# A change to a kernel

A Trainium2 kernel in Tile for eight cores. Each change is traced through the code before it is run; then its result is given, and at the end why.

## The inputs

From the reference program:

~~~python
D_MODEL = 1024
BATCH = 1
SEQ = 256
DEPTH = 2
N_MIXERS = 2
N_GDN_LAYERS = (DEPTH + 1) // 2
N_SB_LAYERS = DEPTH // 2
GDN_HEAD_DIM = 128
GDN_QK_HEADS = D_MODEL // 128
GDN_V_HEADS = 2 * GDN_QK_HEADS
GDN_KEY_DIM = GDN_QK_HEADS * GDN_HEAD_DIM
GDN_VAL_DIM = GDN_V_HEADS * GDN_HEAD_DIM
GDN_CONV_K = 4
GDN_CONV_DIM = 2 * GDN_KEY_DIM + GDN_VAL_DIM
GDN_IN_DIM = GDN_CONV_DIM + GDN_VAL_DIM + 2 * GDN_V_HEADS
GDN_CHUNK = 64
SB_HEAD_DIM = 128
SB_HEADS = D_MODEL // SB_HEAD_DIM
SB_DIM = SB_HEADS * SB_HEAD_DIM
SB_BLOCK = 128
FF_DIM = 7 * D_MODEL // 2
N_EXPERTS = 8
TOP_K = 2
DEEPNORM_ALPHA = (2.0 * DEPTH) ** 0.25
DEEPNORM_BETA = (8.0 * DEPTH) ** -0.25
LN_EPS = 1e-5
RMS_EPS = 1e-6
kernel_name = 'hybrid_gdn_stickbreak_moe_deepnorm'
~~~

The reference program's inputs, by name, type and shape, before any split over the cores:

~~~text
x: bfloat16 [1, 256, 1024]
gdn_w_in: bfloat16 [1, 1024, 6176]
gdn_conv_w: bfloat16 [1, 4, 4096]
gdn_a_log: bfloat16 [1, 16]
gdn_dt_bias: bfloat16 [1, 16]
gdn_norm_w: bfloat16 [1, 128]
gdn_w_out: bfloat16 [1, 2048, 1024]
sb_w_in: bfloat16 [1, 1024, 3072]
sb_w_out: bfloat16 [1, 1024, 1024]
ffn_w_gate: bfloat16 [1, 1024, 3584]
ffn_w_up: bfloat16 [1, 1024, 3584]
ffn_w_down: bfloat16 [1, 3584, 1024]
moe_router: bfloat16 [1, 1024, 8]
moe_w_gate: bfloat16 [1, 8, 1024, 3584]
moe_w_up: bfloat16 [1, 8, 1024, 3584]
moe_w_down: bfloat16 [1, 8, 3584, 1024]
ln_g: bfloat16 [2, 2, 1024]
ln_b: bfloat16 [2, 2, 1024]
~~~

## The kernel

This version passes the check below. Parts that the changes do not touch are left out, as marked.

~~~python
from contextlib import ExitStack
import ml_dtypes
import numpy as np
import concourse.bass as bass
import concourse.tile as tile
from concourse import mybir
ALL = ("core_a", "core_b", "hbm")
GROUPS = [list(range(8))]
BF = mybir.dt.bfloat16
F32 = mybir.dt.float32
I32 = mybir.dt.int32
ACT = mybir.ActivationFunctionType
OP = mybir.AluOpType
ALPHA = 4.0 ** 0.25
LN_EPS = 1e-5
RMS_EPS = 1e-6
CAP = 128
CAP2 = 128
SLOT = 24576
LNEXP, SILU = "natural_log_exp_and_others", "silu_and_others"
def input_shard_spec():
    return {
        "ffn_w_gate": (None, None, ALL),
        "ffn_w_up": (None, None, ALL),
        "ffn_w_down": (None, ALL, None),
        "gdn_w_out": (None, ALL, None),
        "sb_w_out": (None, ALL, None),
        "moe_w_gate": (None, ALL, None, None),
        "moe_w_up": (None, ALL, None, None),
        "moe_w_down": (None, ALL, None, None),
    }
# ... lines 32 to 45 left out
    return np.concatenate([np.asarray(x, np.float64) for x in cols], axis=1).astype(ml_dtypes.bfloat16)
def kernel(tc: tile.TileContext, ins: dict, outs: list) -> None:
    nc = tc.nc
    out = outs[0]
    V, S, G, T = nc.vector, nc.scalar, nc.gpsimd, nc.tensor
# ... lines 51 to 55 left out
    with ExitStack() as st, ExitStack() as ph:
        cp = st.enter_context(tc.sbuf_pool(name="cp", bufs=1))
        wp = st.enter_context(tc.sbuf_pool(name="wp", bufs=1))
        cm = st.enter_context(tc.sbuf_pool(name="cm", bufs=1))
        ap_ = ph.enter_context(tc.sbuf_pool(name="ph_g", bufs=1))
        def phase(name):
            ph.close()
            return ph.enter_context(tc.sbuf_pool(name=f"ph_{name}", bufs=1, reuse_waits="tile"))
        ps = st.enter_context(tc.psum_pool(name="ps", bufs=8))
        def bank(shape, dt=F32, name="bk"):
            return ps.tile(shape, dt, name=name, tag="bk")
        def wtile(slot, off, shape, name):
            return wp.tile(shape, BF, name=name, offset=slot * SLOT + off)
        def table(name):
            i = S.preload_act_table_set(name)
            tc.keep_in_program_order(i)
            return i
        consts = cp.tile([128, 14 * 128], BF, name="consts")
        nc.sync.dma_start(out=consts[:, 0:512], in_=const_dram[:, 0:512])
        ident, ones, uincl, _, ustrict, nlincl, negm = (consts[:, 128 * n:128 * n + 128] for n in range(7))
# ... lines 76 to 84 left out
        wab = cp.tile([128, 8, 4], BF, name="wab")
        rows = cp.tile([1, 4], BF, name="rows")
        cwa = cp.tile([8, 128], BF, name="cwa")
        cwb = cp.tile([9, 128], BF, name="cwb")
# ... lines 89 to 92 left out
        G.dma_start(out=cwb[0:4], in_=cwd[:, bass.ds(pid_g * 256 + 2048, 128)])
        G.dma_start(out=cwb[4:8], in_=cwd[:, bass.ds(pid_g * 256 + 2176, 128)])
        G.dma_start(out=cwb[8:9], in_=ins["gdn_norm_w"][:, :])
# ... lines 96 to 103 left out
        lnr = cp.tile([64, 128], BF, name="lnr")
# ... lines 105 to 122 left out
        rt = cp.tile([128, 8, 8], BF, name="rt")
        def load_sb():
            nc.sync.dma_start(out=swk[:], in_=sw[:, :, bass.ds(pid_sp * 128 + 1024, 128)])
            nc.sync.dma_start(out=swq[:], in_=sw[:, :, bass.ds(pid_sp * 128, 128)])
            nc.sync.dma_start(out=swv[:], in_=sw[:, :, bass.ds(pid_sp * 128 + 2048, 128)])
            nc.sync.dma_start(out=swo[:], in_=ins["sb_w_out"][0])
            nc.sync.dma_start(out=rt[:], in_=ins["moe_router"][0].rearrange("(k p) e -> p k e", p=128))
# ... lines 130 to 134 left out
        def load_moe(i, part, gate=None):
            if part == 0:
                o = order[i] % 6
                mw[i] = (wtile(o, 0, [128, 8, 512], f"mg{i}"), wtile(o, 8192, [128, 8, 512], f"mu{i}"),
                         wtile(o, 16384, [128, 4, 1024], f"md{i}"))
            w, n = part // 2, 4 if part < 4 else 2
            ks = slice(n * (part % 2), n * (part % 2) + n)
            src = (mwg[:, :, i * 512:(i + 1) * 512], mwu[:, :, i * 512:(i + 1) * 512], mwd[:, 4 * i:4 * i + 4])[w]
            x = nc.sync.dma_start(out=mw[i][w][:, ks], in_=src[:, ks])
            if gate is not None:
                tc.add_manual_dep(x.ins, gate.ins.name, mybir.DependencyInfo(
                    mybir.DependencyClass.Sync, mybir.DependencyReason.DATA), reason="pace")
        def load_next(n, gate=None):
            for _ in range(n):
                load_moe(len(loaded) // 6, len(loaded) % 6, gate)
                loaded.append(gate)
        loaded = []
        epsr = cp.tile([128, 2], F32, name="epsr")
        V.memset(epsr[:, 0:1], RMS_EPS)
        V.memset(epsr[:, 1:2], LN_EPS)
        table(LNEXP)
        def rsqrt(dst, src, eps, scale=1.0):
            S.activation(dst, src, ACT.Ln, bias=epsr[:, eps:eps + 1], scale=scale)
            return S.activation(dst, dst, ACT.Exp, scale=-0.5)
        def silu(dst, src):
            return S.activation(dst, src, ACT.Silu)
        def warm(src, n):
            pw_ = bank([128, 512], F32, "warm")
            return [T.matmul(pw_[:, 0:src.shape[1]], src[:, 0:128], src, start=True, stop=True) for _ in range(n)]
        wz0 = wtile(3, 21504, [128, 512], "wz0")
        V.memset(wz0[:], 0.0)
        warm(wz0[:], 7)
        xT = wtile(3, 4096, [128, 8, 256], "xT")
        for t in range(2):
            pt = [bank([128, 4, 128], BF, "pt") for _ in range(2)]
            for k in range(8):
                T.transpose(pt[k // 4][:, k % 4], xr[:, t, k * 128:(k + 1) * 128], ident)
            V.tensor_copy(xT[:, 0:4, t * 128:(t + 1) * 128], pt[0][:])
            S.copy(xT[:, 4:8, t * 128:(t + 1) * 128], pt[1][:])
        pad = ap_.tile([128, 4, 259], BF, name="pad")
        G.memset(pad[:, :, 0:3], 0.0)
        cv = ap_.tile([128, 2, 256], F32, name="cv")
        se = ap_.tile([128, 2, 256], F32, name="se")
        vT = ap_.tile([128, 2, 256], BF, name="vT")
        convs = ((wk, 0), (wq, 0), (wv, 0), (wv, 128))
        cwt = cp.tile([128, 17], F32, name="cwt")
        diag = wtile(3, 17408, [128, 16, 128], "diag")
        def proj(n):
            w, o = convs[n]
            pp = bank([128, 256], F32, "pp")
            for k in range(8):
                T.matmul(pp[:], w[:, k, o:o + 128], xT[:, k], start=(k == 0), stop=(k == 7))
            S.copy(pad[:, n, 3:259], pp[:])
        def conv(n):
            pc = bank([128, 256], F32, "pc")
            for j in range(4):
                T.matmul(pc[:], diag[:, 4 * n + j], pad[:, n, j:j + 256], start=(j == 0), stop=(j == 3))
            return pc
        def silu_le(dst, src, tmp):
            S.activation(tmp, src, ACT.Exp, scale=-1.0)
            V.tensor_scalar(tmp, tmp, 1e18, None, OP.min)
            S.activation(tmp, tmp, ACT.Ln, bias=1.0)
            S.activation(tmp, tmp, ACT.Exp, scale=-1.0)
            V.tensor_tensor(dst, tmp, src, OP.mult)
        sq = ap_.tile([128, 2, 256], BF, name="sq")
        kq = ap_.tile([128, 2, 256], BF, name="kq")
        rn = ap_.tile([128, 2, 256], F32, name="rn")
        def l2norm(n):
            V.tensor_tensor(sq[:, n], cv[:, n], cv[:, n], OP.mult)
            pss = bank([128, 256], F32, "pss")
            T.matmul(pss[:], ones, sq[:, n], start=True, stop=True)
            rsqrt(rn[:, n], pss[:], 0)
            V.scalar_tensor_tensor(kq[:, n], cv[:, n], 1.0 if n == 0 else 128.0 ** -0.5, rn[:, n], OP.mult, OP.mult)
        def diags_of(eng, lo, hi):
            for n in range(lo, hi):
                eng.tensor_scalar(diag[:, n], ident, cwt[:, n:n + 1], None, OP.mult)
        vz = ap_.tile([128, 4, 256], F32, name="vz")
        zs = ap_.tile([128, 2, 256], F32, name="zs")
        def late_evac(n, src):
            V.tensor_scalar(vz[:, n], src, -43.0, None, OP.max)
        p1 = bank([128, 8], BF, "p1")
        T.transpose(p1[:], cwa[:], ident[0:8, 0:8])
        V.tensor_copy(cwt[:, 0:8], p1[:])
        proj(0)
# ... lines 219 to 222 left out
        hp = cp.tile([128, 4], F32, name="hp")
# ... lines 224 to 228 left out
        u = ap_.tile([128, 2, 4], F32, name="u")
        V.tensor_scalar(u[:, :, 0:2], pab[:, :, 0:2], -1.0, None, OP.mult)
        V.tensor_tensor(u[:, :, 2:4], pab[:, :, 2:4], hp[:, 2:4].unsqueeze(1).to_broadcast([128, 2, 2]), OP.add)
        nu = ap_.tile([128, 2, 4], F32, name="nu")
        V.scalar_tensor_tensor(nu[:], u[:], -1.0, u[:], OP.mult, OP.min)
        ea = cp.tile([128, 2], F32, name="ea")
        S.activation(ea[:], hp[:, 0:2], ACT.Exp)
        eu = ap_.tile([128, 2, 4], F32, name="eu")
        S.activation(eu[:], nu[:], ACT.Exp)
        lu = ap_.tile([128, 2, 4], F32, name="lu")
        S.activation(lu[:], eu[:], ACT.Ln, bias=1.0)
        sp = ap_.tile([128, 2, 4], F32, name="sp")
        V.scalar_tensor_tensor(sp[:], u[:], 0.0, lu[:], OP.max, OP.add)
        lnb = ap_.tile([128, 2, 2], F32, name="lnb")
        V.tensor_scalar(lnb[:], sp[:, :, 0:2], -1.0, None, OP.mult)
        g = ap_.tile([128, 2, 2], F32, name="g")
# ... lines 245 to 247 left out
        p1 = bank([128, 10], BF, "p1b")
        T.transpose(p1[:, 0:9], cwb[:], ident[0:9, 0:9])
        V.tensor_copy(cwt[:, 8:17], p1[:, 0:9])
        diags_of(G, 8, 16)
# ... lines 252 to 254 left out
        g2 = ap_.tile([128, 2, 2, 2], BF, name="g2")
# ... lines 256 to 260 left out
        for n in range(2):
            T.matmul(pgc[:, 1], uincl, g2[:, n, 1], start=(n == 0), stop=False)
            T.matmul(pgc[:, 1], ones, g2[:, n, 0], start=False, stop=(n == 1))
        gc = ap_.tile([128, 2, 2], F32, name="gc")
        V.tensor_copy(gc[:], pgc[:])
        pgr = [bank([128, 256], F32, "pgr") for _ in range(2)]
        urow = consts[:, 256:512]
        for h in range(2):
            gb = [[g2[:, n, t, h:h + 1].to_broadcast([128, 128]) for t in range(2)] for n in range(2)]
            for n in range(2):
                T.matmul(pgr[h][:], gb[n][0], urow, start=(n == 0), stop=False)
            for n in range(2):
                T.matmul(pgr[h][:, 128:256], gb[n][1], uincl, start=False, stop=(n == 1))
        dt_ = ap_.tile([128, 2, 384], F32, name="dt")
        lgc = ap_.tile([128, 2], F32, name="lgc")
# ... lines 276 to 282 left out
        lt = ap_.tile([128, 2, 384], BF, name="lt")
        at = ap_.tile([128, 2, 384], BF, name="at")
        lm = [wtile(3, 8192 + 1024 * n, [128, 2, 2, 128], f"lm{n}") for n in range(7)]
        mk = [consts[:, 896 + 128 * n:1024 + 128 * n].unsqueeze(1).to_broadcast([128, 2, 128]) for n in range(7)]
        chains = [(h, t) for h in range(2) for t in range(2)]
        xx = {}
        def diags(a, h):
            return a[:, h].rearrange("p (b c) -> p b c", c=128)[:, 0:3:2]
        def start_chain(h):
            V.tensor_tensor(lm[0][:, h], diags(lt, h), mk[0], OP.mult)
            for t in range(2):
                x0 = ap_.tile([128, 2, 128], BF, name=f"xx{h}{t}", bufs=2)
                V.tensor_tensor(x0[:, 1], lm[0][:, h, t], ident, OP.add)
                px = bank([128, 128], BF, "px0")
                T.transpose(px[:], x0[:, 1], ident)
                S.copy(x0[:, 0], px[:])
                xx[h, t] = x0
        def scores(n, dst):
            pkk = bank([128, 384], F32, "pkk")
            T.matmul(pkk[:, 0:256], kq[:, 0, 0:128], kq[:, n], start=True, stop=True)
            T.matmul(pkk[:, 256:384], kq[:, 0, 128:256], kq[:, n, 128:256], start=True, stop=True)
            for h in range(2):
                V.tensor_tensor(dst[:, h], pkk[:], dt_[:, h], OP.mult)
                if n == 0:
                    start_chain(h)
        proj(2)
        scores(0, lt)
        warm(kq[:, 0], 4)
        for n in range(1, 7):
            for h in range(2):
                (V if n < 3 else G).tensor_tensor(lm[n][:, h], diags(lt, h), mk[n], OP.mult)
        hown = cm.tile([128, 8, 32], F32, name="hown", bufs=2)
        lnt = cp.tile([128, 2, 4, 8], F32, name="lnt")
        V.tensor_copy(hown[:], xT[:, :, bass.ds(pid_v * 32, 32)])
        vr = ap_.tile([128, 2, 2, 128], BF, name="vr")
        pv = bank([128, 2, 2, 128], BF, "pv")
        def mm8(pp, w, o):
            for k in range(8):
                T.matmul(pp[:], w[:, k, o:o + 128], xT[:, k], start=(k == 0), stop=(k == 7))
                if k % 2:
                    yield
        def conv_y(n):
            pc = bank([128, 256], F32, "pc")
            for j in range(4):
                T.matmul(pc[:], diag[:, 4 * n + j], pad[:, n, j:j + 256], start=(j == 0), stop=(j == 3))
                if j == 1:
                    yield
            late_evac(n - 2, pc[:])
            yield
        def silu_y(n):
# ... lines 333 to 339 left out
            if n < 2:
                V.tensor_tensor(vT[:, n], tmp, vz[:, n], OP.mult)
            else:
                V.scalar_tensor_tensor(zs[:, n - 2], vz[:, n], cwt[:, 16:17], tmp, OP.mult, OP.mult)
            yield
        def z_y(h):
            pp = bank([128, 256], F32, "pz")
            yield from mm8(pp, wz, h * 128)
            late_evac(2 + h, pp[:])
            yield
        def filler():
# ... lines 351 to 375 left out
            for t in range(2):
                for h in range(2):
                    T.transpose(pv[:, t, h], vT[:, h, t * 128:(t + 1) * 128], ident)
                yield
            V.tensor_copy(vr[:], pv[:])
# ... lines 381 to 384 left out
        for lev in range(1, 7):
            for h, t in chains:
                x0 = xx[h, t]
                x1 = ap_.tile([128, 2, 128], BF, name=f"xx{h}{t}", bufs=2)
                pz = bank([128, 128], F32, "pzz")
                px = bank([128, 2, 128], F32, "px")
                Z = ap_.tile([128, 128], BF, name=f"Z{h}{t}", bufs=2)
                T.matmul(pz[:], lm[lev][:, h, t], x0[:, 0], start=True, stop=True)
                V.tensor_copy(Z[:], pz[:])
                if lev < 6:
                    T.matmul(px[:, 0], ident, x0[:, 0], start=True, stop=False)
                    T.matmul(px[:, 0], x0[:, 1], Z[:], start=False, stop=True)
                T.matmul(px[:, 1], ident, x0[:, 1], start=True, stop=False)
                T.matmul(px[:, 1], Z[:], x0[:, 1], start=False, stop=True)
                if lev < 6:
                    S.copy(x1[:], px[:])
                elif h == 0:
                    V.tensor_copy(x1[:, 1], px[:, 1])
                else:
                    S.copy(x1[:, 1], px[:, 1])
                xx[h, t] = x1
                for _ in range(2):
                    next(fill, None)
        for _ in fill:
            pass
        w_ = ap_.tile([128, 2, 2, 128], BF, name="w_")
        r1 = ap_.tile([128, 2, 128], BF, name="r1")
        osq = ap_.tile([128, 2, 256], BF, name="osq")
        orn = ap_.tile([128, 2, 256], F32, name="orn")
        og = ap_.tile([128, 2, 256], BF, name="og")
        def cp_(h, dst, src):
            (V.tensor_copy if h == 0 else S.copy)(dst, src)
        pw = [bank([128, 3, 128], F32, "pw") for h in range(2)]
        po = [bank([128, 256], F32, "po") for h in range(2)]
# ... lines 419 to 421 left out
        for _ in silu_y(3):
            pass
        for h in range(2):
            T.matmul(pw[h][:, 1], lt[:, h, 128:256], w_[:, 0, h], start=True, stop=True)
            V.tensor_tensor(r1[:, h], vr[:, 1, h], pw[h][:, 1], OP.subtract)
        for h in range(2):
            T.matmul(pw[h][:, 2], xx[h, 1][:, 1], r1[:, h], start=True, stop=True)
            cp_(h, w_[:, 1, h], pw[h][:, 2])
        for h in range(2):
            T.matmul(po[h][:], w_[:, 0, h], at[:, h, 0:256], start=True, stop=False)
            T.matmul(po[h][:, 128:256], w_[:, 1, h], at[:, h, 256:384], start=False, stop=True)
            S.activation(osq[:, h], po[h][:], ACT.Square)
            V.tensor_tensor(zs[:, h], po[h][:], zs[:, h], OP.mult)
        warm(kq[:, 0], 6)
        for h in range(2):
            pos_ = bank([128, 256], F32, "pos_")
            T.matmul(pos_[:], ones, osq[:, h], start=True, stop=True)
            rsqrt(orn[:, h], pos_[:], 0, scale=1.0 / 128)
            V.tensor_tensor(og[:, h], zs[:, h], orn[:, h], OP.mult)
        warm(kq[:, 0], 10)
        p2 = bank([128, 64], BF, "p2")
        T.transpose(p2[:], lnr[:], ident[0:64, 0:64])
        V.tensor_copy(lnt[:].rearrange("p a b c -> p (a b c)"), p2[:])
        G.tensor_copy(fm[:, :, 0:64], fg[:, :, 384:448])
        G.tensor_copy(fm[:, :, 64:128], fu[:, :, 384:448])
        def evac(i, dst, src):
            if i % 2 == 0:
                return V.tensor_copy(dst, src)
            return S.copy(dst, src)
        def out_half(half, lhs, rhs, nk, add=None):
            ysend = add or cm.tile([128, 8, 4, 32], BF, name="ys", bufs=2)
            for mm in range(4):
                py = bank([128, 256], F32, "py")
                for k in range(nk):
                    T.matmul(py[:], lhs(k, 4 * half + mm), rhs(k), start=(k == 0), stop=(k == nk - 1))
                dst = ysend[:, :, mm, :]
                src = py[:].rearrange("p (r t) -> p r t", r=8)
                if add:
                    V.tensor_tensor(dst, dst, src, OP.add)
                else:
                    evac(mm, dst, src)
            return ysend
        def send_half(name, half, ysend):
            rec = cm.tile([128, 8, 128], BF, name="rec", bufs=2)
            with tc.collective(replica_groups=GROUPS, shared_outs=[rec[:]], sems=1, stream=f"rs_{name}{half}") as cc:
                (s,) = cc.sems
                inc = cc.remote_dma_broadcast_einops(
                    rec[:], ysend[:].rearrange("p r m t -> p r (m t)"), remote_sem=s, rearrange="R P S F -> S P R F")
                cc.wait_inc(s, inc, acquire=[rec[:]])
            return rec
        def out_proj(name, lhs, rhs, nk):
            halves = []
            for half in range(2):
                ysend = out_half(half, lhs, rhs, nk)
                halves.append(send_half(name, half, ysend))
            warm(ysend[:].rearrange("p a b c -> p (a b c)")[:, 0:256], 3)
            return halves
        def reduce_ln(name, idx, recs, hown):
            y = cm.tile([128, 8, 32], F32, name="lny")
            yb = cm.tile([128, 8, 2, 32], BF, name="lnyb")
            pst = bank([128, 2, 32], F32, "pst")
            hf = [slice(0, 4), slice(4, 8)]
            gap = None
            psums = [bank([128, 4, 32], F32, "prs") for _ in range(2)]
            for half in range(2):
                for s_ in range(8):
                    m = T.matmul(psums[half][:].rearrange("p a b -> p (a b)"), ident, recs[half][:, s_], start=(s_ == 0), stop=(s_ == 7))
                    gap = gap or m
            if idx < 3:
                load_next(2, gap)
            for half in range(2):
                yh = y[:, hf[half]]
                V.scalar_tensor_tensor(yh, hown[:, hf[half]], ALPHA, psums[half][:], OP.mult, OP.add)
                S.copy(yb[:, hf[half], 0], yh)
                V.tensor_tensor(yb[:, hf[half], 1], yh, yh, OP.mult)
                for k in range(4 * half, 4 * half + 4):
                    T.matmul(pst[:], ones, yb[:, k], start=(k == 0), stop=(k == 7))
            st_ = cm.tile([128, 3, 32], F32, name="lnst")
            S.activation(st_[:, 1], pst[:, 0], ACT.Square, scale=1.0 / 32)
            var = V.tensor_tensor(st_[:, 2], pst[:, 1], st_[:, 1], OP.subtract)
            V.tensor_scalar(st_[:, 0], pst[:, 0], 1.0 / 1024, None, OP.mult)
            rsqrt(st_[:, 2], st_[:, 2], 1, scale=1.0 / 1024)
            if idx < 3:
                warm(yb[:].rearrange("p a b c -> p (a b c)")[:, 256:512], 7)
                pw_ = bank([128, 96], F32, "warm")
                stf = st_[:].rearrange("p a b -> p (a b)")
                for _ in range(4):
                    T.matmul(pw_[0:96, :], stf, stf, start=True, stop=True)
            hs = []
            bb = lnt[:, 1, idx].unsqueeze(2).to_broadcast([128, 8, 32])
            with tc.issue_after(var.ins):
                for half in range(2):
                    yh = y[:, hf[half]]
                    V.tensor_tensor(yh, yh, st_[:, 0].unsqueeze(1).to_broadcast([128, 4, 32]), OP.subtract)
                for half in range(2):
                    yh = y[:, hf[half]]
                    V.tensor_tensor(yh, yh, lnt[:, 0, idx, hf[half]].unsqueeze(2).to_broadcast([128, 4, 32]), OP.mult)
                for half in range(2):
                    yh = y[:, hf[half]]
                    V.tensor_tensor(yh, yh, st_[:, 2].unsqueeze(1).to_broadcast([128, 4, 32]), OP.mult)
                    o = cm.tile([128, 4, 32], BF, name=f"hs{half}")
                    dst = o[:] if idx < 3 else o[:].rearrange("p (j c) t -> p c j t", j=2)
                    src = [a if idx < 3 else a.rearrange("p (c j) t -> p c j t", j=2) for a in (yh, bb[:, hf[half]])]
                    V.tensor_tensor(dst, src[0], src[1], OP.add)
                    hs.append(o)
            hn = None
            if idx < 3:
                hn = cm.tile([128, 8, 32], F32, name="hown", bufs=2)
                G.tensor_tensor(hn[:], y[:], bb, OP.add)
            return hs, hn
        def gather(name, hs):
            res = []
            for half in range(2):
                hT = cm.tile([128, 8, 4, 32], BF, name=f"hT{half}", bufs=2)
                with tc.collective(replica_groups=GROUPS, shared_outs=[hT[:]], sems=1, stream=f"ag_{name}{half}") as cc:
# ... lines 537 to 540 left out
                    cc.wait_inc(s, inc, acquire=[hT[:]])
                res.append(hT)
            warm(hs[1][:].rearrange("p a b -> p (a b)"), 24)
            return lambda k: res[k // 4][:, :, k % 4]
        load_sb()
        load_next(7)
        ys = out_proj("g", lambda k, m: wo[:, k, m * 128:(m + 1) * 128], lambda k: og[:, k], 2)
        hs, hn = reduce_ln("g", 0, ys, hown)
        table(SILU)
        hT = gather("g", hs)
        ap_ = phase("f")
        hid = ap_.tile([128, 4, 256], BF, name="hid")
        G.memset(hid[0:64, 3], 0.0)
        sg = ap_.tile([128, 4, 256], F32, name="sg")
        first = None
        hi = slice(64, 128)
        pg = [bank([128, 256], F32, "pg") for _ in range(4)]
        pu = [bank([128, 256], F32, "pu") for _ in range(3)] + [pg[3]]
        for chunks, mats in (((3, 0), [(fm, 0, pg[3]), (fg, 0, pg[0]), (fu, 0, pu[0])]),
                             ((1, 2), [(fg, 1, pg[1]), (fg, 2, pg[2]), (fu, 1, pu[1]), (fu, 2, pu[2])])):
            for kh in range(2):
                for w, m, p in mats:
                    for k in range(4 * kh, 4 * kh + 4):
                        i = T.matmul(p[:], w[:, k, m * 128:(m + 1) * 128], hT(k), start=(k == 0), stop=(k == 7))
                        first = first or i
            for c in chunks:
                rows = hi if c == 3 else slice(0, 128)
                silu(sg[rows, c], pg[c][0:64] if c == 3 else pg[c][:])
            for c in chunks:
                rows = hi if c == 3 else slice(0, 128)
                V.tensor_tensor(hid[rows, c], sg[rows, c], pu[c][rows], OP.mult)
        table(LNEXP)
        load_next(6, first)
        fk = (3, 0, 1, 2)
        ys = out_proj("f", lambda k, m: fd[:, fk[k], m * 128:(m + 1) * 128], lambda k: hid[:, fk[k]], 4)
        hs, hn = reduce_ln("f", 1, ys, hn)
        hT = gather("f", hs)
        ap_ = phase("s")
        slf = cp.tile([128, 2, 128], F32, name="slf")
        G.tensor_copy(slf[:, 0], nlincl)
        G.tensor_scalar(slf[:, 1], ones, -1.0, None, OP.mult)
        qk = ap_.tile([128, 2, 256], BF, name="sqk")
        first = None
        pk = bank([128, 256], F32, "pk")
        pq = [bank([128, 128], F32, "pq") for _ in range(2)]
        for kh in range(2):
            for w in (swk, swq):
                for k in range(4 * kh, 4 * kh + 4):
                    for p, t in ((pk, slice(0, 8)),) if w is swk else ((pq[1], slice(4, 8)), (pq[0], slice(0, 4))):
                        i = T.matmul(p[:], w[:, k], hT(k)[:, t], start=(k == 0), stop=(k == 7))
                        first = first or i
        V.tensor_scalar(qk[:, 0], pk[:], 128.0 ** -0.5, None, OP.mult)
        S.copy(qk[:, 1, 128:256], pq[1][:])
        V.tensor_copy(qk[:, 1, 0:128], pq[0][:])
        load_next(4, first)
        def logits(pa, pb, last):
            for p, s_, t in ((pa[1], 1, 1), (pa[0], 0, 1), (pb, 0, 0)):
                T.matmul(p[:], qk[:, 0, s_ * 128:s_ * 128 + 128], qk[:, 1, t * 128:t * 128 + 128], start=True, stop=last and s_ != t)
                if s_ == t:
                    T.matmul(p[:], ident, negm, start=False, stop=last)
        za, zb = [bank([128, 128], F32, f"za{t}") for t in range(2)], bank([128, 128], F32, "zb")
        logits(za, zb, True)
        na = ap_.tile([128, 2, 128], F32, name="na")
        nb = ap_.tile([128, 128], F32, name="nb")
# ... lines 605 to 612 left out
        att = ap_.tile([128, 3, 128], BF, name="att")
        logits(la, lb, False)
        T.matmul(la[1][:], slf[:, 0], na[:, 1], start=False, stop=True)
        T.matmul(la[0][:], slf[:, 1], na[:, 1], start=False, stop=False)
        T.matmul(la[0][:], slf[:, 0], na[:, 0], start=False, stop=True)
        T.matmul(lb[:], slf[:, 0], nb[:], start=False, stop=True)
        S.activation(att[:, 2], la[1][:], ACT.Exp)
        S.activation(att[:, 1], la[0][:], ACT.Exp)
        S.activation(att[:, 0], lb[:], ACT.Exp)
        vt = ap_.tile([128, 256], BF, name="svt")
# ... lines 623 to 626 left out
        vs = ap_.tile([128, 2, 128], BF, name="vs")
        pp = bank([128, 2, 128], BF, "pvs2")
        for t in range(2):
            T.transpose(pp[:, t], vt[:, t * 128:(t + 1) * 128], ident)
        V.tensor_copy(vs[:], pp[:])
        warm(qk[:, 0], 2)
        poT = [bank([128, 128], F32, "poT") for _ in range(2)]
        T.matmul(poT[1][:], vs[:, 0], att[:, 1], start=True, stop=False)
        T.matmul(poT[1][:], vs[:, 1], att[:, 2], start=False, stop=True)
        T.matmul(poT[0][:], vs[:, 0], att[:, 0], start=True, stop=True)
        oT = ap_.tile([128, 256], BF, name="oT")
        V.tensor_copy(oT[:, 128:256], poT[1][:])
        S.copy(oT[:, 0:128], poT[0][:])
        warm(qk[:, 0], 4)
        ys = out_proj("s", lambda k, m: swo[:, m * 128:(m + 1) * 128], lambda k: oT[:], 1)
        hs, hn = reduce_ln("s", 2, ys, hn)
        table(SILU)
        hT = gather("s", hs)
        ap_ = phase("m")
        iota_f = cp.tile([128, max(CAP, CAP2)], F32, name="iota_f")
        G.iota(iota_f[:], pattern=[[1, max(CAP, CAP2)]], base=0, channel_multiplier=0, allow_small_or_imprecise_dtypes=True)
        iota8 = cp.tile([128, 8], F32, name="iota8")
        G.iota(iota8[:], pattern=[[1, 8]], base=0, channel_multiplier=0, allow_small_or_imprecise_dtypes=True)
        pidf = cp.tile([128, 1], F32, name="pidf")
        V.tensor_copy(pidf[:], iota8[:, bass.ds(pid_v, 1)])
        hc = ap_.tile([128, 8, 256], BF, name="hc")
        for k in range(8):
            i = evac(k % 4 == 3, hc[:, k].rearrange("p (r t) -> p r t", r=8), hT(k))
            if k == 0:
                load_next(13, i)
# ... lines 657 to 660 left out
        m8 = ap_.tile([128, 2, 8], F32, name="m8")
        ix = ap_.tile([128, 2, 8], mybir.dt.uint32, name="ix")
        oh = ap_.tile([128, 2, 2], BF, name="oh")
        msk = ap_.tile([128, 2], BF, name="msk")
        gt = ap_.tile([128, 2, 3], F32, name="gt")
        gate = ap_.tile([128, 2], BF, name="gate")
# ... lines 667 to 671 left out
        V.tensor_tensor(gt[:, :, 2], m8[:, :, 1], m8[:, :, 0], OP.subtract)
        V.tensor_tensor(msk[:], oh[:, :, 0], oh[:, :, 1], OP.add)
        hrow = ap_.tile([128, 2, 1024], BF, name="hrow")
        for t in range(2):
            pt = bank([128, 8, 128], BF, "pt2")
            for k in range(8):
                T.transpose(pt[:, k], hc[:, k, t * 128:(t + 1) * 128], ident)
            for j in range(2):
                S.copy(hrow[:, t, 512 * j:512 * j + 512], pt[:, 4 * j:4 * j + 4])
            if t == 0:
                S.activation(gt[:, :, 1], gt[:, :, 2], ACT.Tanh, scale=0.5)
        warm(hc[:, 0], 2)
        ppos = bank([128, 3], F32, "ppos")
        terms = {0: [(ustrict, 0)], 1: [(ustrict, 1), (ones, 0)], 2: [(ones, 0), (ones, 1)]}
        for c, parts in terms.items():
            for n, (w, t) in enumerate(parts):
                for e in range(2):
                    T.matmul(ppos[:, c:c + 1], w, oh[:, t, e:e + 1], start=(n == e == 0), stop=(n == len(parts) - 1 and e == 1))
        warm(hc[:, 0], 5)
        posf = ap_.tile([128, 2], F32, name="posf")
        V.scalar_tensor_tensor(posf[:], ppos[:, 0:2], 1.0, msk[:], OP.add, OP.mult)
        def one_hot(base, n, tag):
            P = ap_.tile([128, 2, n], BF, name=f"P{tag}")
            for t in range(2):
                V.tensor_scalar(P[:, t], iota_f[:, 0:n], float(base + 1), posf[:, t:t + 1], OP.add, OP.is_equal)
            return P
        cnt = ap_.tile([1, 2], I32, name="cnt")
        V.tensor_scalar(cnt[:, 1:2], ppos[0:1, 2:3], 1.0, float(CAP), OP.max, OP.min)
        V.tensor_copy(cnt[:, 0:1], ppos[0:1, 2:3])
        def gates():
            G.tensor_tensor(gt[:, :, 0], oh[:, :, 1], oh[:, :, 0], OP.subtract)
            G.tensor_tensor(gt[:, :, 1], gt[:, :, 1], gt[:, :, 0], OP.mult)
            G.tensor_tensor(gt[:, :, 1], gt[:, :, 1], msk[:], OP.add)
            G.tensor_scalar(gate[:], gt[:, :, 1], 0.5, None, OP.mult)
        def dispatch(base, n, tag):
            if tag:
                P = one_hot(base, n, tag)
            else:
                P = P0
                gates()
            xg = ap_.tile([128, 8, n], BF, name=f"xg{tag}")
            for q in range(4):
                pxg = bank([128, 2, n], F32, "pxg")
                for k in range(2):
                    kk = 2 * q + k
                    for t in range(2):
                        T.matmul(pxg[:, k], hrow[:, t, kk * 128:(kk + 1) * 128], P[:, t], start=(t == 0), stop=(t == 1))
                evac(q, xg[:, 2 * q:2 * q + 2], pxg[:])
            pgs = bank([n, 1], F32, "pgs")
            for t in range(2):
                T.matmul(pgs[:], P[:, t], gate[:, t:t + 1], start=(t == 0), stop=(t == 1))
            gs = ap_.tile([n, 1], F32, name=f"gs{tag}")
            V.tensor_copy(gs[:], pgs[:])
            pS = bank([n, 2, 128], BF, "pS")
            for t in range(2):
                T.transpose(pS[:, t], P[:, t], ident)
            Sm = ap_.tile([n, 256], BF, name=f"Sm{tag}")
            V.tensor_copy(Sm[:], pS[:].rearrange("p t c -> p (t c)"))
            return xg, gs, Sm
        def slice_hidden(i, xg, n):
            wg, wu, _ = mw[i]
            pg = bank([128, 4, n], F32, "mpg")
            pu = bank([128, 4, n], F32, "mpu")
            for w, p in ((wg, pg), (wu, pu)):
                for m in range(4):
                    for k in range(8):
                        T.matmul(live(p[:, m]), w[:, k, m * 128:(m + 1) * 128], live(xg[:, k]), start=(k == 0), stop=(k == 7))
            sg, up = sgu[i % 2], sgu[2]
            hd = ap_.tile([128, 4, n], BF, name="mhd", tag=f"mhd{n}", bufs=2)
            silu(sg[:].shape_from_register(shape_s), pg[:].shape_from_register(shape_s))
            V.tensor_copy(up[:].shape_from_register(shape_v), pu[:].shape_from_register(shape_v))
            V.tensor_tensor(hd[:], sg[:], up[:], OP.mult)
            return hd
        def slice_down(i, hd, pd, first, last):
            wd = mw[i][2]
            for k, m in [(k, m) for j in range(2) for k in range(4) for m in range(4 * j, 4 * j + 4)]:
                    T.matmul(live(pd[m // 4][:, m % 4]), wd[:, k, m * 128:(m + 1) * 128], live(hd[:, k]),
                             start=(first and k == 0 and m % 4 == 0), stop=(last and k == 3), skip_group_check=True)
        def slots_out(pd, gs, n, tag):
            ysl = ap_.tile([n, 1024], BF, name=f"ysl{tag}")
            for j in range(2):
                o, i = (a.shape_from_register((shape_v, shape_s)[j]) for a in (yt[:, 4 * j:4 * j + 4], pd[j][:]))
                V.tensor_copy(o, i) if j == 0 else S.activation(o, i, ACT.Copy)
            for j in range(2):
                pyt = bank([n, 4, 128], BF, "pyt")
                for m in range(4):
                    T.transpose(pyt[:, m], yt[:, 4 * j + m], ident)
                src = pyt[:].rearrange("p a b -> p (a b)")
                if j == 0:
                    V.tensor_scalar(ysl[:, 0:512], src, gs[:], None, OP.mult)
                else:
                    S.mul(ysl[:, 512:1024], src, gs[:])
            return ysl
        P0 = one_hot(0, CAP, "")
        count = nc.values_load(cnt[:, 0:1], min_val=0, max_val=256)
        used = nc.values_load(cnt[:, 1:2], min_val=1, max_val=CAP)
        shape_t, shape_v, shape_s = T.shape_register(0), V.shape_register(0), S.shape_register(0)
        yt = ap_.tile([128, 8, CAP], BF, name="yt")
        G.memset(yt[:], 0.0)
        sgu = [ap_.tile([128, 4, CAP], F32, name=f"sgu{a}") for a in range(3)]
        for a in sgu:
            G.memset(a[:], 0.0)
        def live(a):
            return a.shape_from_register(shape_t)
        tc.keep_in_program_order(V.move_shape([shape_v], [[(1, used), (CAP, 4)]]))
        tc.keep_in_program_order(S.move_shape([shape_s], [[(1, used), (CAP, 4)]]))
        xg, gs, Sm = dispatch(0, CAP, "")
        pd = [bank([128, 4, CAP], F32, f"mpd{j}") for j in range(2)]
        streamed = tc.keep_in_program_order(T.move_shape([shape_t], [[(1, used)]]))
        with tc.issue_after(streamed.ins):
            prev = None
            for n, i in enumerate(range(7)):
                hd = slice_hidden(i, xg, CAP)
                if prev is not None:
                    slice_down(prev[0], prev[1], pd, n == 1, False)
                if n == 0:
                    load_next(6)
                prev = (i, hd)
            table(LNEXP)
            slice_down(prev[0], prev[1], pd, False, True)
        ysl = slots_out(pd, gs, CAP, "")
        ysm = [out_half(half, lambda e, m: ysl[:, m * 128:(m + 1) * 128], lambda e: Sm[:], 1) for half in range(2)]
        with tc.If(count > CAP):
            rest = [dispatch(base, CAP2, f"o{n}") for n, base in enumerate(range(CAP, 256, CAP2))]
            og_ = wtile(1, 0, [128, 8, 512], "og_")
            ou_ = wtile(1, 8192, [128, 8, 512], "ou_")
            od_ = wtile(1, 16384, [128, 4, 1024], "od_")
            ya = [wp.tile([CAP2, 1024], F32, name=f"ya{n}", offset=2 * SLOT + 4096 * n) for n in range(len(rest))]
            for t in ya:
                V.memset(t[:], 0.0)
            with tc.For_i(0, 7, 1) as it:
                nc.sync.dma_start(out=og_[:], in_=mwg[:, :, bass.ds(it * 512, 512)])
                nc.sync.dma_start(out=ou_[:], in_=mwu[:, :, bass.ds(it * 512, 512)])
                nc.sync.dma_start(out=od_[:], in_=mwd[:, bass.ds(it * 4, 4)])
                for n, (xg2, _, _) in enumerate(rest):
                    pg, pu = (bank([CAP2, 512], F32, "opg") for _ in range(2))
                    for w, p in ((og_, pg), (ou_, pu)):
                        for k in range(8):
                            T.matmul(p[:], xg2[:, k], w[:, k], start=(k == 0), stop=(k == 7))
                    sg = wp.tile([CAP2, 512], F32, name="osg", offset=2 * SLOT + 8192)
                    hr = wp.tile([CAP2, 512], BF, name="ohr", offset=2 * SLOT + 10240)
                    hd = wp.tile([128, 4, CAP2], BF, name="ohd", offset=2 * SLOT + 11264)
                    silu(sg[:], pg[:])
                    V.tensor_tensor(hr[:], sg[:], pu[:], OP.mult)
                    pt = bank([128, 4, CAP2], BF, "opt")
                    for k in range(4):
                        T.transpose(pt[:, k], hr[:, k * 128:(k + 1) * 128], ident[0:CAP2, 0:CAP2])
                    V.tensor_copy(hd[:], pt[:])
                    for j in range(2):
                        pd2 = bank([CAP2, 512], F32, "opd")
                        for k in range(4):
                            T.matmul(pd2[:], hd[:, k], od_[:, k, j * 512:(j + 1) * 512], start=(k == 0), stop=(k == 3))
                        yj = ya[n][:, j * 512:(j + 1) * 512]
                        V.tensor_tensor(yj, yj, pd2[:], OP.add)
            for n, (_, gs2, Sm2) in enumerate(rest):
                yo = wp.tile([CAP2, 1024], BF, name="yo", offset=2 * SLOT + 12288)
                V.tensor_scalar(yo[:], ya[n][:], gs2[:], None, OP.mult)
                for half in range(2):
                    out_half(half, lambda e, m: yo[:, m * 128:(m + 1) * 128], lambda e: Sm2[:], 1, add=ysm[half])
        ys = [send_half("m", half, ysm[half]) for half in range(2)]
        first = warm(ysm[1][:].rearrange("p a b c -> p (a b c)")[:, 0:256], 14)[0]
        tc.add_manual_dep(table(LNEXP).ins, first.ins.name, mybir.DependencyInfo(
            mybir.DependencyClass.Sync, mybir.DependencyReason.DATA), reason="in this block")
        hs, hn = reduce_ln("m", 3, ys, hn)
        rows_ = out[0].rearrange("(r t) (c p) -> c t r p", r=8, c=4)
        orow = [ap_.tile([64, 256], BF, name=f"orow{half}") for half in range(2)]
        for half in range(2):
            pf = bank([64, 2, 128], BF, "pf")
            for j in range(2):
                T.transpose(pf[:, j], hs[half][:, 2 * j:2 * j + 2].rearrange("p c t -> p (c t)"), ident)
            evac(half, orow[half][:], pf[:].rearrange("p a b -> p (a b)"))
        fin = [ap_.tile([64, 8, 256], BF, name=f"fin{half}") for half in range(2)]
        for half in range(2):
            with tc.collective(replica_groups=GROUPS, shared_outs=[fin[half][:]], sems=1, stream=f"fin{half}") as cc:
                (s,) = cc.sems
                inc = cc.remote_dma_broadcast_einops(fin[half][:], orow[half][:], remote_sem=s, repeat="R P F -> S P R F")
                cc.wait_inc(s, inc, acquire=[fin[half][:]])
        for half in range(2):
            for c in range(2):
                (nc.sync if c == 0 else nc.scalar).dma_start(out=rows_[2 * half + c], in_=fin[half][32 * c:32 * c + 32])
~~~

## The check

Each version is built for the chip and then run in the instruction-level simulator with its race detector on. The run must end, and the outputs must be finite and agree with the reference within bounds. A version can fail by a data race, a semaphore race, a deadlock, NaN or inf, wrong values, a read of memory that it has not written, or a refusal by the build. The simulator fills memory that was never written with NaN and refuses most reads of bytes that still belong to an earlier tile. Tile gives a tile its slot at its first write; tiles of one tag take their slots in the order in which the code first writes them, while other ready work may be reordered; a deadlock over slots is found when the kernel is built. The race detector takes semaphore waits and drains, with what follows from them, as order. Queue order serves between TensorE's matmuls and transposes, except in the row-tile case below; on another engine it does not order a compute instruction's write after an earlier compute instruction's read, whatever the distance. It also counts as data races, when nothing orders them, two engines on one PSUM bank and 32-partition quadrant, reads included; two matmuls from different row tiles of one tiling mode into one bank and quadrant; and two Pool instructions in which different Q7 cores both read or both write the same 16 partitions, the cores being counted from each operand's start partition. A wait on an engine's compute instruction covers its earlier compute instructions. Most reads of SBUF or PSUM bytes last written under another tensor's name are refused, padding included.

## Change 1, to the kernel above

~~~diff
--- before.py
+++ after.py
@@ -448,18 +448,19 @@
             if i % 2 == 0:
                 return V.tensor_copy(dst, src)
             return S.copy(dst, src)
-        def out_half(half, lhs, rhs, nk, add=None):
-            ysend = add or cm.tile([128, 8, 4, 32], BF, name="ys", bufs=2)
+        def out_half(half, lhs, rhs, nk, extra=None):
+            ysend = cm.tile([128, 8, 4, 32], BF, name="ys", bufs=2)
             for mm in range(4):
                 py = bank([128, 256], F32, "py")
                 for k in range(nk):
-                    T.matmul(py[:], lhs(k, 4 * half + mm), rhs(k), start=(k == 0), stop=(k == nk - 1))
+                    T.matmul(py[:], lhs(k, 4 * half + mm), rhs(k), start=(k == 0), stop=(k == nk - 1 and extra is None),
+                             skip_group_check=extra is not None)
+                if extra is not None:
+                    T.matmul(py[:].shape_from_register(shape_x), ident, extra[:, 4 * half + mm].shape_from_register(shape_x),
+                             start=False, stop=True, skip_group_check=True)
                 dst = ysend[:, :, mm, :]
                 src = py[:].rearrange("p (r t) -> p r t", r=8)
-                if add:
-                    V.tensor_tensor(dst, dst, src, OP.add)
-                else:
-                    evac(mm, dst, src)
+                evac(mm, dst, src)
             return ysend
         def send_half(name, half, ysend):
             rec = cm.tile([128, 8, 128], BF, name="rec", bufs=2)
@@ -703,7 +704,7 @@
             G.tensor_tensor(gt[:, :, 1], gt[:, :, 1], gt[:, :, 0], OP.mult)
             G.tensor_tensor(gt[:, :, 1], gt[:, :, 1], msk[:], OP.add)
             G.tensor_scalar(gate[:], gt[:, :, 1], 0.5, None, OP.mult)
-        def dispatch(base, n, tag):
+        def dispatch(base, n, tag, bank=bank):
             if tag:
                 P = one_hot(base, n, tag)
             else:
@@ -778,21 +779,26 @@
         xg, gs, Sm = dispatch(0, CAP, "")
         pd = [bank([128, 4, CAP], F32, f"mpd{j}") for j in range(2)]
         streamed = tc.keep_in_program_order(T.move_shape([shape_t], [[(1, used)]]))
+        shape_x = T.shape_register(1)
+        hidden = []
         with tc.issue_after(streamed.ins):
-            prev = None
-            for n, i in enumerate(range(7)):
-                hd = slice_hidden(i, xg, CAP)
-                if prev is not None:
-                    slice_down(prev[0], prev[1], pd, n == 1, False)
-                if n == 0:
+            for i in range(6):
+                hidden.append(slice_hidden(i, xg, CAP))
+                if i:
+                    slice_down(i - 1, hidden[i - 1], pd, i == 1, False)
+                if i == 0:
                     load_next(6)
-                prev = (i, hd)
-            table(LNEXP)
-            slice_down(prev[0], prev[1], pd, False, True)
-        ysl = slots_out(pd, gs, CAP, "")
-        ysm = [out_half(half, lambda e, m: ysl[:, m * 128:(m + 1) * 128], lambda e: Sm[:], 1) for half in range(2)]
+        ysx = wtile(3, 0, [128, 8, 256], "ysx")
+        G.memset(ysx[:, :, 0:1], 0.0)
+        tc.keep_in_program_order(T.move_shape([shape_x], [[(1, 1)]]))
+        held = [bank([128, 512], F32, f"held{n}") for n in range(3)] + [bank([128, 1024], BF, "held3")]
+        def held_bank(shape, dt=F32, name=""):
+            n = 3 if dt == BF else {"pxg": 0, "opg": 0, "pgs": 1, "opu": 1, "opd": 2, "px": 2}[name]
+            free = int(np.prod(shape[1:]))
+            a = held[n][0:shape[0], 0:free]
+            return a.rearrange("p (a b) -> p a b", b=shape[2]) if len(shape) == 3 else a
         with tc.If(count > CAP):
-            rest = [dispatch(base, CAP2, f"o{n}") for n, base in enumerate(range(CAP, 256, CAP2))]
+            rest = [dispatch(base, CAP2, f"o{n}", held_bank) for n, base in enumerate(range(CAP, 256, CAP2))]
             og_ = wtile(1, 0, [128, 8, 512], "og_")
             ou_ = wtile(1, 8192, [128, 8, 512], "ou_")
             od_ = wtile(1, 16384, [128, 4, 1024], "od_")
@@ -804,7 +810,7 @@
                 nc.sync.dma_start(out=ou_[:], in_=mwu[:, :, bass.ds(it * 512, 512)])
                 nc.sync.dma_start(out=od_[:], in_=mwd[:, bass.ds(it * 4, 4)])
                 for n, (xg2, _, _) in enumerate(rest):
-                    pg, pu = (bank([CAP2, 512], F32, "opg") for _ in range(2))
+                    pg, pu = (held_bank([CAP2, 512], F32, a) for a in ("opg", "opu"))
                     for w, p in ((og_, pg), (ou_, pu)):
                         for k in range(8):
                             T.matmul(p[:], xg2[:, k], w[:, k], start=(k == 0), stop=(k == 7))
@@ -813,25 +819,34 @@
                     hd = wp.tile([128, 4, CAP2], BF, name="ohd", offset=2 * SLOT + 11264)
                     silu(sg[:], pg[:])
                     V.tensor_tensor(hr[:], sg[:], pu[:], OP.mult)
-                    pt = bank([128, 4, CAP2], BF, "opt")
+                    pt = held_bank([128, 4, CAP2], BF, "opt")
                     for k in range(4):
                         T.transpose(pt[:, k], hr[:, k * 128:(k + 1) * 128], ident[0:CAP2, 0:CAP2])
                     V.tensor_copy(hd[:], pt[:])
                     for j in range(2):
-                        pd2 = bank([CAP2, 512], F32, "opd")
+                        pd2 = held_bank([CAP2, 512], F32, "opd")
                         for k in range(4):
                             T.matmul(pd2[:], hd[:, k], od_[:, k, j * 512:(j + 1) * 512], start=(k == 0), stop=(k == 3))
                         yj = ya[n][:, j * 512:(j + 1) * 512]
                         V.tensor_tensor(yj, yj, pd2[:], OP.add)
-            for n, (_, gs2, Sm2) in enumerate(rest):
-                yo = wp.tile([CAP2, 1024], BF, name="yo", offset=2 * SLOT + 12288)
-                V.tensor_scalar(yo[:], ya[n][:], gs2[:], None, OP.mult)
-                for half in range(2):
-                    out_half(half, lambda e, m: yo[:, m * 128:(m + 1) * 128], lambda e: Sm2[:], 1, add=ysm[half])
+            yo = []
+            for n, (_, gs2, _) in enumerate(rest):
+                yo.append(wp.tile([CAP2, 1024], BF, name=f"yo{n}", offset=2 * SLOT + 12288 + 2048 * n))
+                V.tensor_scalar(yo[n][:], ya[n][:], gs2[:], None, OP.mult)
+            for m in range(8):
+                px = held_bank([128, 256], F32, "px")
+                for n, (_, _, Sm2) in enumerate(rest):
+                    T.matmul(px[:], yo[n][:, m * 128:(m + 1) * 128], Sm2[:], start=(n == 0), stop=(n == len(rest) - 1))
+                V.tensor_copy(ysx[:, m], px[:])
+            tc.keep_in_program_order(T.move_shape([shape_x], [[(1, 256)]]))
+        hidden.append(slice_hidden(6, xg, CAP))
+        for i in (5, 6):
+            slice_down(i, hidden[i], pd, False, i == 6)
+        table(LNEXP)
+        ysl = slots_out(pd, gs, CAP, "")
+        ysm = [out_half(half, lambda e, m: ysl[:, m * 128:(m + 1) * 128], lambda e: Sm[:], 1, extra=ysx) for half in range(2)]
         ys = [send_half("m", half, ysm[half]) for half in range(2)]
-        first = warm(ysm[1][:].rearrange("p a b c -> p (a b c)")[:, 0:256], 14)[0]
-        tc.add_manual_dep(table(LNEXP).ins, first.ins.name, mybir.DependencyInfo(
-            mybir.DependencyClass.Sync, mybir.DependencyReason.DATA), reason="in this block")
+        warm(ysm[1][:].rearrange("p a b c -> p (a b c)")[:, 0:256], 14)
         hs, hn = reduce_ln("m", 3, ys, hn)
         rows_ = out[0].rearrange("(r t) (c p) -> c t r p", r=8, c=4)
         orow = [ap_.tile([64, 256], BF, name=f"orow{half}") for half in range(2)]
~~~

### Trace

1. Hunks in order.
   - `out_half`: the `add` path goes. With `extra`, a closing matmul of `ident` by `extra[:, 4 * half + mm]`, sized by `shape_x`, is added into `py`.
   - `dispatch`: gains a parameter `bank=bank`.
   - Main loop: runs six slices, and hidden tiles are kept in a list.
   - New: `ysx` (slot 3, 4096 bytes), TensorE shape register 1, four `held` banks of tag `bk`, `held_bank`.
   - `If`: moves ahead of slice 6 and of the down products of slices 5 and 6. All its PSUM comes from `held`; it writes `ysx` and sets `shape_x` to 256.
   - Tail: slice 6, downs 5 and 6, table, `slots_out`, `out_half(..., extra=ysx)`. The manual dependency on the table load goes.

2. Slice order. Trip i=0 makes hidden 0 and calls `load_next(6)`. Trip 1 makes hidden 1, then down 0 with `first` true. Trip 5 makes hidden 5, then down 4. After the `If` come hidden 6, down 5 and down 6 with `last` true. Every slice has one hidden and one down.
   Tag `mhd128` has two buffers: hidden 6 takes the buffer of hidden 4, whose last reader is down 4, issued before the `If`. Hidden 5 sits in the other buffer. No cycle there.

3. Loads. Parts before the loop: 7+2+6+2+4+2+13 = 36, six slices. The six at i=0 are slice 6, giving 42 = 7 x 6. So `mw[6]` exists before `slice_hidden(6)`.

4. PSUM count. `pd` holds two banks across the `If`, `held` four, and `mpg`/`mpu` two: eight of eight. First writes follow code order: pairs of slice 5, then held 0 (`pxg`), 1 (`pgs`), 3 (`pS`), 2 (`opd`) inside the `If`, then the pair of slice 6. Does any first write wait on a later reader? The slice 5 pair is released by silu and the copy that feed `hd`, ahead of the `If`. Held banks have no reader after it. In `slots_out`, `pyt` can use slots freed by slice 6 or held. The order has no slot cycle.

5. Accumulation across the `If`. `pd` receives `start` only at down 0, for `m % 4 == 0`. Matmuls in between go to other banks. The Trainium skill's PSUM page confines a `first_mm` clear to one 2 KiB bank, so the bits in `pd` survive and downs 5 and 6 add.

6. `held_bank` shapes. `pxg` [128,2,128] F32 is held 0, 256 columns, split with b=128. `pgs` [128,1] is held 1. `pS` and `opt` are BF16 and go to held 3, of 1024 x 2 = 2048 bytes, one bank; the conditional takes 3 before any name lookup, so the missing `opt` and `pS` keys do not matter. `opg`, `opu`, `opd`, `px` map to 0, 1, 2, 2. The results are access patterns, and the later `[:, k]` and `[:]` apply to them.
   Reuse: `opd` at j=1 overwrites what `V.tensor_tensor(yj, yj, pd2[:], OP.add)` read at j=0. Both go through one tile, so Tile's access history puts the wait there. `pxg` for q=0..3 closes likewise. Across loop trips the back edge is a full barrier.

7. `shape_x`. `T.move_shape([shape_x], [[(1, 1)]])` is kept in program order before the `If`; `[[(1, 256)]]` is inside. The only readers are in `out_half` with `extra`, after the `If`, in a later block on the same engine. `shape_x` is assigned before those calls; earlier calls have `extra` None and never evaluate it. Whether register index 1 is accepted on TensorE is not shown by the Trainium skill.

8. The closing matmul, branch not taken: it reads column 0 of each of `ysx[:, m]`. The writer is `G.memset(ysx[:, :, 0:1], 0.0)`, all eight rows of m, same name. It adds zero to column 0 of `py`, whose bit the `start=True` matmul set. Columns 1 to 255 are not read, so no NaN enters.
   Branch taken: `V.tensor_copy(ysx[:, m], px[:])` fills all 256 columns for m=0..7, and the register is 256. The order is memset (Pool), copy (VectorE), matmul, all on one tile. The indices match: `4 * half + mm` covers 0..7 and `ysx[:, m]` came from `yo[n][:, m*128:(m+1)*128]` times `Sm2`. Only one overflow block exists, `range(128, 256, 128)`, so one start/stop matmul.

9. Values. Overflow passes once through BF16 in `ysx` and is added in F32 before the copy to `ysend`; previously it was added to a BF16 `ysend`. The new rounding is of the same order as before. `stop` is false on the first matmul with `extra`; `skip_group_check` is set on both.

10. Bytes in `wp`. `ysx` takes bytes 0..4095 of slot 3, inside an `mg` tile. `og_`, `ou_`, `od_` fill slot 1; `ya`, `osg`, `ohr`, `ohd` and `yo0` (12288..14335) lie in slot 2. These writes now precede reads of `mw[6]` and of `mw[5][2]`. Does slice 6 own slot 1, 2 or 3, or slice 5 slot 1 or 2? If so, an early write would wait for a weight still to be read. The line giving `order` is left out, so this cannot be settled. Slice 5's `mg` in slot 3 would be harmless, since hidden 5 is past. Within the `If`, `ohd` ends at 11264+1024 = 12288, where `yo0` starts.

11. Activation tables. SILU was loaded at `table(SILU)`, and the old LNEXP load ahead of the `If` is gone. The `If` uses Silu and copies, so both paths leave SILU for `slice_hidden(6)`. `table(LNEXP)` then follows the last silu in program order, and `reduce_ln` needs Ln and Exp after it. The removed manual dependency tied a table load to a matmul in its block; the new load is kept in program order after slice 6's silu, in the same block.

12. Removed waits. The old `add` path read and rewrote `ysend` in the `If`; that is gone together with its instructions. `ys` keeps two buffers and two tiles. `send_half` still reads finished `ysm`; no collective or semaphore changes.

13. Neighbours. The memset on Pool is followed by no overlapping Pool access. VectorE and ScalarE evacuations of `py` wait on its final matmul, the `extra` one, through the tile, so no engine pair shares a bank unordered.

14. Weighing. No printed line yields a race, a cycle or an unwritten read. The riskiest new access is the register-sized read of `ysx`, closed by the memset of column 0 and by the move to 256 paired with the full copy. The open point is slot ownership through `order`; a clash there would most likely end in a cycle over slots. The forecast is a pass.

Verdict before the run: it passes the check (chance of passing: 66 in 100).

### Result

The version passed the check.

## Why change 1 passed

A near version deadlocked:

~~~text
concourse.bass_interp.DeadlockException: Deadlock detected!
Tile pxg_2324 (needed by I-2319, BassTileConditionalBlock from kernel.py::794) is waiting for a slot of tag 'bk' of pool 'ps' (bufs=8); only 2 of that tag's slots are held (by mpd0_1722, mpd1_1723), but this control-flow block can't start until as many are free as its body uses.
If the tiles on a line above must be live at the same time, raise bufs= for their tag or give some of them another tag.
Core 0, ins I-2448, InstMatmult from kernel.py::739 deadlocked waiting for instruction I-2443, InstMatmult from kernel.py::833 to start in instruction I-2448
[cut]
~~~

From that version to this one:

~~~diff
--- before.py
+++ after.py
@@ -705,5 +705,5 @@
             G.tensor_tensor(gt[:, :, 1], gt[:, :, 1], msk[:], OP.add)
             G.tensor_scalar(gate[:], gt[:, :, 1], 0.5, None, OP.mult)
-        def dispatch(base, n, tag):
+        def dispatch(base, n, tag, bank=bank):
             if tag:
                 P = one_hot(base, n, tag)
@@ -792,6 +792,12 @@
         G.memset(ysx[:, :, 0:1], 0.0)
         tc.keep_in_program_order(T.move_shape([shape_x], [[(1, 1)]]))
+        held = [bank([128, 512], F32, f"held{n}") for n in range(3)] + [bank([128, 1024], BF, "held3")]
+        def held_bank(shape, dt=F32, name=""):
+            n = 3 if dt == BF else {"pxg": 0, "opg": 0, "pgs": 1, "opu": 1, "opd": 2, "px": 2}[name]
+            free = int(np.prod(shape[1:]))
+            a = held[n][0:shape[0], 0:free]
+            return a.rearrange("p (a b) -> p a b", b=shape[2]) if len(shape) == 3 else a
         with tc.If(count > CAP):
-            rest = [dispatch(base, CAP2, f"o{n}") for n, base in enumerate(range(CAP, 256, CAP2))]
+            rest = [dispatch(base, CAP2, f"o{n}", held_bank) for n, base in enumerate(range(CAP, 256, CAP2))]
             og_ = wtile(1, 0, [128, 8, 512], "og_")
             ou_ = wtile(1, 8192, [128, 8, 512], "ou_")
@@ -805,5 +811,5 @@
                 nc.sync.dma_start(out=od_[:], in_=mwd[:, bass.ds(it * 4, 4)])
                 for n, (xg2, _, _) in enumerate(rest):
-                    pg, pu = (bank([CAP2, 512], F32, "opg") for _ in range(2))
+                    pg, pu = (held_bank([CAP2, 512], F32, a) for a in ("opg", "opu"))
                     for w, p in ((og_, pg), (ou_, pu)):
                         for k in range(8):
@@ -814,10 +820,10 @@
                     silu(sg[:], pg[:])
                     V.tensor_tensor(hr[:], sg[:], pu[:], OP.mult)
-                    pt = bank([128, 4, CAP2], BF, "opt")
+                    pt = held_bank([128, 4, CAP2], BF, "opt")
                     for k in range(4):
                         T.transpose(pt[:, k], hr[:, k * 128:(k + 1) * 128], ident[0:CAP2, 0:CAP2])
                     V.tensor_copy(hd[:], pt[:])
                     for j in range(2):
-                        pd2 = bank([CAP2, 512], F32, "opd")
+                        pd2 = held_bank([CAP2, 512], F32, "opd")
                         for k in range(4):
                             T.matmul(pd2[:], hd[:, k], od_[:, k, j * 512:(j + 1) * 512], start=(k == 0), stop=(k == 3))
@@ -829,5 +835,5 @@
                 V.tensor_scalar(yo[n][:], ya[n][:], gs2[:], None, OP.mult)
             for m in range(8):
-                px = bank([128, 256], F32, "px")
+                px = held_bank([128, 256], F32, "px")
                 for n, (_, _, Sm2) in enumerate(rest):
                     T.matmul(px[:], yo[n][:, m * 128:(m + 1) * 128], Sm2[:], start=(n == 0), stop=(n == len(rest) - 1))
~~~

The riskiest place is PSUM slots of tag `bk` across the `If`. `pd` is started in the loop at `slice_down(0, ...)` and read by `slots_out` only after `slice_down(6, ...)`, so its two banks stay held while the `If` stands between. In the starting kernel `slots_out` came before the `If`, which protected it there.

The message supplies the deciding rule: the block "can't start until as many are free as its body uses". With the near version's `bank` calls, the body made 19 tiles: four `pxg`, `pgs`, `pS`, two `opg`, one `opt`, two `opd` and eight `px`. Six slots were free beside `mpd0` and `mpd1`. The block waited for more, likely all eight, while `pd` could be freed only by work after the block.

`held = [bank([128, 512], F32, f"held{n}") for n in range(3)] + [bank([128, 1024], BF, "held3")]` gives the body four tiles, reused through `held_bank`. Two plus four is six of eight, so the block can start. Reuse, as with `opd` at j=0 and j=1, is ordered by Tile's access tracking on the one tile.

The register-sized read of `ysx` also holds: `G.memset(ysx[:, :, 0:1], 0.0)` covers the one column read when the branch is skipped.

The trace in hindsight. The forecast was right. Step 4 decided it, through its count of `pd` and `held` and "The order has no slot cycle". It treated slots tile by tile; the rule that a conditional block needs its whole body's slots free before it starts is known only from the message, and the count still fits: two held plus four wanted. One detail of step 10 is false: slice 5 in slot 2 would be no clash, since by then only its `md` part (bytes 16384 to 24575) is still to be read, and the `If` writes nothing in that slot above byte 14335. Step 10 rested on the left-out `order` line, and step 7 left open TensorE shape register 1; the pass settles both for the build and for the path that the simulator ran; nothing printed shows whether `count > CAP` was ever true. On a chip: not run.

To carry over. When a conditional block is moved between the writes and the last read of PSUM tiles that its body does not use, add the slots they hold across it to the slots its body uses; the sum must fit the tag's bufs before the block can start. A body uses one slot per distinct tile, but apparently never more than bufs: the `If` of the starting kernel also writes 19 tiles of tag `bk`, and it passed with none held across it.
